# A change to a kernel

A Trainium2 kernel in Tile. Each change is traced through the code before it is run; then its result is given, and at the end why.

## The inputs

From the reference program:

~~~python
D_MODEL = 1024
BATCH = 1
SEQ = 256
DEPTH = 2
CHUNK = 64
Q_BLOCK = 128
RMS_EPS = 1e-6
SUBLN_EPS = 1e-5
D_MIX = D_MODEL
D_FF = 4 * D_MODEL
DA_WIDTH = D_MIX // 4
DA_V = 64
DA_HEADS = DA_WIDTH // DA_V
DA_QK = DA_V // 2
MLA_WIDTH = D_MIX // 4
MLA_V = 64
MLA_HEADS = MLA_WIDTH // MLA_V
MLA_NOPE = 64
MLA_ROPE = 32
MLA_Q_LORA = D_MODEL // 4
MLA_KV_LORA = D_MODEL // 8
ROPE_THETA = 10000.0
SSM_WIDTH = D_MIX - DA_WIDTH - MLA_WIDTH
SSM_HEAD_DIM = 64
SSM_HEADS = SSM_WIDTH // SSM_HEAD_DIM
SSM_GROUPS = 2
SSM_STATE = 64
CONV_WIDTH = 4
CONV_CH = SSM_WIDTH + 2 * SSM_GROUPS * SSM_STATE
IN_SIZES = (DA_WIDTH, DA_WIDTH, DA_WIDTH, MLA_Q_LORA, MLA_KV_LORA, MLA_ROPE, SSM_WIDTH, CONV_CH, SSM_HEADS)
D_IN = sum(IN_SIZES)
DEPTH_2 = 1
HEAD_DIM = 64
D_RWKV = D_MODEL // 2
RWKV_HEADS = D_RWKV // HEAD_DIM
DECAY_LORA = 64
ICL_LORA = 64
GATE_LORA = 128
RWKV_GN_EPS = 64e-5
D_MOBA = D_MODEL // 2
MOBA_HEADS = D_MOBA // HEAD_DIM
MOBA_BLOCK = 256
MOBA_TOPK = 3
def setup_inputs(seed=0):
    out = dict(first_inputs(seed))
    for name, value in second_inputs(seed + 1).items():
        if name != "x":
            out[name + "_2"] = value
    return out
def setup_inputs(seed=0):
    import zlib
    import numpy as np
    out = dict(_drawn_inputs(seed))
    spreads = {}
    factors = {'diff_lambda': 4.063,
     'diff_subln_g': 149.075,
     'mla_q_norm_g': 31.306,
     'mla_kv_norm_g': 28.959,
     'conv_b': 3.45,
     'ssm_norm_g': 118.792,
     'rwkv_w2_2': 4.917,
     'rwkv_a0_2': 6.912,
     'rwkv_k_k_2': 4.683,
     'rwkv_k_a_2': 3.62,
     'rwkv_ln_w_2': 4.846,
     'rwkv_ln_b_2': 8.0,
     'ssm_a_re_2': 200.0,
     'ssm_glu_b_2': 22.533,
     'gate_b_2': 4.346,
     'router_group_b_2': 8.0,
     'router_expert_b_2': 20.848,
     'ln2_b_2': 2.735,
     'ssm_a_im_2': 32.008,
     'ssm_b_re_2': 37.88,
     'ssm_b_im_2': 44.027,
     'ssm_c_re_2': 37.696,
     'ssm_c_im_2': 38.648,
     'ssm_log_dt_2': 32.568}
    for name, (base, spread) in spreads.items():
        noise = np.random.default_rng([zlib.crc32(name.encode()), seed]).standard_normal(out[name].shape)
        drawn = base * np.exp(spread * noise) if base else spread * noise
        out[name] = jnp.asarray(drawn.astype(out[name].dtype))
    for name, factor in factors.items():
        out[name] = (out[name] * factor).astype(out[name].dtype)
    return out
~~~

## The kernel

This version passes the check below. Parts that the changes do not touch are left out, as marked.

~~~python
import math
from contextlib import ExitStack, contextmanager
from itertools import chain, zip_longest
import numpy as np
import concourse.bass as bass
import concourse.tile as tile
from concourse import mybir
import concourse._compat as _compat
def _quiet(msg, *args, **kwargs):
    kwargs.pop("level", None)
_compat.warn_once_per_call_stack = _quiet
_compat.log.warn_once_per_call_stack = _quiet
# ... lines 13 to 25 left out
P = 128
T = 256
# ... lines 28 to 33 left out
def _consts():
# ... lines 35 to 38 left out
    c["ones"] = np.ones((P, P))
# ... lines 40 to 85 left out
_G0 = ["ident", "i8", "ones", "tri", "rep", "blk2", "invf", "rsg"]
# ... lines 87 to 91 left out
_G3B = ["stri", "ones"]
# ... lines 93 to 171 left out
def _unit(name, x):
    k = name[0]
    if k == "ada":
        _, l, j, h = name
        return _kmaj(x["w_ada"][l][h * T:(h + 1) * T, j * 1024:(j + 1) * 1024], _QUAD)
    if k == "in":
        _, l, what, s = name
# ... lines 179 to 187 left out
    if k == "av":
        _, l, h = name
        return _kmaj(x["w_in"][l][h * 512:(h + 1) * 512, 512:768])
    if k == "uq":
        _, l, s = name
# ... lines 193 to 199 left out
    if k in ("ukv", "ukvv"):
        _, l, s = name
# ... lines 202 to 240 left out
def _extra(x):
    e = {}
    for k in ("b", "c"):
        re, im = (x[f"ssm_{k}_{q}_2"][0] for q in ("re", "im"))
# ... lines 245 to 250 left out
class Prog:
# ... lines 252 to 266 left out
        self.after = False
# ... lines 268 to 290 left out
    def pt(self, shape, tag, dt=F32):
        return self.ps.tile(shape, dt, name="ps_" + tag, tag=tag, bufs=self.pb[tag])
    @contextmanager
    def inorder(self, what=2):
        o, self.ordered = self.ordered, what
        yield
        self.ordered = o
# ... lines 298 to 313 left out
    def mm(self, out, l, r, start=True, stop=True, **k):
        i = self.nc.tensor.matmul(out, l, r, start=start, stop=stop, **k)
        if self.after:
            self.after = False
            return self.tc.keep_in_program_order(i)
        return self.pin(i, 1)
    def tr(self, out, in_, p0=0):
        n = in_.shape[0]
        return self.pin(self.nc.tensor.transpose(out, in_, self.C("ident")[p0:p0 + n, p0:p0 + n]), 1)
    def C(self, name):
        g = _GOF[name]
        o, n = _OFF[g][0][name]
        return self.ct[g][:, o:o + n]
# ... lines 327 to 410 left out
        self.mm(out, lh, rh, start=start, stop=False, **k)
        self.mm(out, lh, rl, start=False, stop=False, **k)
        self.mm(out, ll, rh, start=False, stop=stop, **k)
# ... lines 414 to 422 left out
        ps = self.pt([P, T], "d")
# ... lines 424 to 427 left out
    def tokmajor(self, name, X, kt, n, per):
        xh, xl = X
        ps = [self.pt([P, n], "d") for _ in range(2)]
# ... lines 431 to 447 left out
    def rsqrt(self, pool, x, n, mul, add, floor=None):
# ... lines 449 to 459 left out
        for _ in range(3):
# ... lines 461 to 483 left out
    def start1(self, pool):
# ... lines 485 to 491 left out
        with self.inorder():
# ... lines 493 to 502 left out
    def ada(self, l, j):
# ... lines 504 to 506 left out
        ps = self.pt([P, T], "d")
        for k in range(8):
            if k % 2 == 0:
                raw = self.unit(("ada", l, j, k // 2), 2048)
            for q in range(4):
                o = k % 2 * 1024 + q * T
                self.mm(ps[32 * q:32 * q + 32], self.cond[:, k:k + 1].to_broadcast([P, 32]), raw[:, o:o + T],
                        start=(k == 0), stop=(k == 7), skip_group_check=True)
        del raw
        self.after = True
# ... lines 517 to 532 left out
    def adasum(self):
        self.adacopy()
        for g, _ in self.adal:
            next(g, None)
        self.adal = []
    def adas(self, n):
        for _ in range(n):
# ... lines 540 to 547 left out
    def filler(self, n, every):
        for _ in range(n):
            self.adas(1)
            for _ in range(every):
                yield
    def rope(self, pool):
        nc, g = self.nc, self.l01b
        pi = self.sb(pool, [P, T], "posi", I32)
        I = self.I["positions"]
        nc.gpsimd.dma_start(pi, bass.AP(tensor=I.tensor, offset=I.offset, ap=[[0, P], [1, T]]))
        a = self.sb(pool, [P, T], "rpa")
        self.tc.keep_in_program_order(nc.vector.tensor_copy(a, pi))
        self.ts(a, a, self.C("invf"), None, OP.mult)
        r = self.sb(pool, [P, T], "rpr")
        self.reduce_angle(pool, r, a, [P, T])
        self.cosT = self.sb(g, [P, T], "cosT")
        self.sinT = self.sb(g, [P, T], "sinT")
        self.sincos(pool, self.sinT, self.cosT, r, [P, T])
        self.ts(self.sinT, self.sinT, self.C("rsg"), None, OP.mult)
    def reduce_angle(self, pool, r, a, shape, tag="rd_k", k=None):
        if k is None:
            k = self.sb(pool, shape, tag)
        self.ts(k, a, 1.0 / TWO_PI, 12582912.0, OP.mult, OP.add)
        self.ts(k, k, 12582912.0, None, OP.subtract)
        c1 = 6.28125
        c2 = float(np.float32(1.93500518798828125e-3))
        c3 = TWO_PI - c1 - c2
        self.stt(r, k, -c1, a, OP.mult, OP.add)
        self.stt(r, k, -c2, r, OP.mult, OP.add)
        self.stt(r, k, -c3, r, OP.mult, OP.add)
        pf = float(np.nextafter(np.float32(math.pi), np.float32(0)))
        self.ts(r, r, pf, -pf, OP.min, OP.max)
    def sincos(self, pool, s, c, r, shape, tag="rd_k"):
        ab = self.sb(pool, shape, tag)
        self.stt(ab, r, -1.0, r, OP.mult, OP.max)
        self.act(s, r, AF.Sin)
        self.act(c, ab, AF.Sin, bias=self.eps[:, 0:1], scale=-1.0)
    def sumsq_cols(self, ps, sq, k, last):
        for i in range(2):
            self.mm(ps[:, i:i + 1], sq[:, i * P:(i + 1) * P], self.C("ones")[:, 0:1],
                    start=(k == 0 and i == 0), stop=last, skip_group_check=True)
    def row_bcast(self, out, colap):
        self.tr(out, colap.to_broadcast([P, P]))
    def xsums(self, xT):
        ps = self.pt([P, 2], "o")
        sq = self.sb(self.xp, [P, 8, T], "xh")
        for m in range(4):
            c = slice(2 * m, 2 * m + 2)
            self.act(sq[:, c], xT[:, c], AF.Square)
            if m:
                self.tt(sq[:, 0:2], sq[:, 0:2], sq[:, c], OP.add)
        for k in range(2):
            self.sumsq_cols(ps, sq[:, k], k, k == 1)
        self.ts(self.sx, ps, 1.0, None, OP.mult)
        return self.rsqrt(self.l01, self.sx, 2, 1.0 / 1024, 1e-6)
    def rowsof(self, y):
        rp = self.pt([P, T], "o")
        for i in range(2):
            self.row_bcast(rp[:, i * P:(i + 1) * P], y[:, i:i + 1])
        return rp
    def gains(self, pool, l, j, after):
        A = self.sb(pool, [P, 8], "pn_B" if after else "pn_A")
        o = 24 * (j // 2) + 8
        if after:
            self.tt(A, self.mod[l][:, o + 8:o + 16], self.col(f"ng{l}{j}"), OP.mult)
        else:
            self.stt(A, self.mod[l][:, o:o + 8], 1.0, self.col(f"ng{l}{j}"), OP.add, OP.mult)
        return A
    def postnorm(self, pool, xT, acc, l, j, n=0, n1=None, n2=None, yB=None):
        B = self.gains(pool, l, j, True)
        sq = self.sb(self.xp, [P, 8, T], "xh")
        if yB is None:
            t = self.sb(self.xp, [P, 8, T], "xl")
            yB = [t[:, 0:4], t[:, 4:8]]
        ps = self.pt([P, 2], "o")
        for m in range(4):
            self.act(sq[:, 2 * m:2 * m + 2], acc[m], AF.Square)
            if 0 < m < 3:
                self.tt(sq[:, 0:2], sq[:, 0:2], sq[:, 2 * m:2 * m + 2], OP.add)
        for i, k in enumerate((6, 7, 0, 1)):
            self.sumsq_cols(ps, sq[:, k], i, i == 3)
        if n1:
            self.presplit(n1)
            self.presplit2(n1)
            self.presplit(n2)
        for k in range(8):
# ... lines 634 to 641 stand in the diff
        if part == 0:
            self.tt(y, y, rp[:, None, :].to_broadcast([P, 2, T]), OP.mult)
        else:
            self.tt(xT[:, c], y, xT[:, c], OP.add)
    def begin(self, xT, pre, l, j, U, sq, names, tags):
        y, _, yB = pre
        pre.clear()
        m = self.mod[l]
        o = 24 * (j // 2)
        A = self.gains(self.l01, l, j, False)
        uh, ul = U
        sh = m[:, o:o + 8]
        sh = sh[:, :, None].to_broadcast([P, 8, 2])
        self.act(uh[:, :, T:T + 2], sh)
        self.tt(ul[:, :, T:T + 2], sh, uh[:, :, T:T + 2].bitcast(F32), OP.subtract)
# ... lines 657 to 663 stand in the diff
            W = [self.pre.pop(nm) for nm in names[:2]]
        def strip(o, W, k, parts=(0, 1, 2)):
            c = slice(k * P, k * P + P)
            for i in parts:
                self.mm(o, W[i // 2][:, c], (uh, ul)[i % 2][:, k, 0:T + 2], start=(k == 0 and i == 0),
                        stop=(k == 7 and i == 2))
        for q in range(5):
            if q < 4 and y is not None:
                self.xstep(xT, yB, rp, q, 0)
            if q:
                for k in (2 * q - 2, 2 * q - 1):
                    self.stt(ul[:, k, 0:T], xT[:, k], A[:, k:k + 1], uh[:, k, 0:T].bitcast(F32), OP.mult, OP.subtract)
            if q < 4:
                if y is not None:
                    self.xstep(xT, yB, rp, q, 1)
                for k in (2 * q, 2 * q + 1):
                    self.act(uh[:, k, 0:T], xT[:, k], scale=A[:, k:k + 1])
                if y is not None:
                    self.act(sq[:, 2 * q:2 * q + 2], xT[:, 2 * q:2 * q + 2], AF.Square)
            if q:
                for k in (2 * q - 2, 2 * q - 1):
                    for i in range(2):
                        strip(ps[i], W[i], k)
        W = None
        cs = self.sb(self.l01, [P, 8], "pn_c")
        for i in range(2):
            self.act(cs[:, i:i + 1], ps[i][:, T:T + 1])
        if y is not None:
            self.presplit2(names[2])
            for q in range(1, 4):
                self.tt(sq[:, 0:2], sq[:, 0:2], sq[:, 2 * q:2 * q + 2], OP.add)
        rs = self.sb(self.l01, [P, T], "pn_r")
        y2 = self.y0
        for i, nm in enumerate(names[2:]):
            if i > 1:
                self.presplit2(nm)
            if i + 3 < len(names):
                self.presplit(names[i + 3])
                if i == 0:
                    self.presplit2(names[3])
            if i == min(2, len(names) - 3):
                self.act(rs, self.rowsof(y2))
            W = self.pre.pop(nm)
            p = self.pt([P, T + 2], tags[2 + i])
            for parts in ((0, 1), (2,)):
                for k in range(8):
                    strip(p, W, k, parts)
            ps.append(p)
            self.act(cs[:, 2 + i:3 + i], p[:, T:T + 1])
            if i == 0 and y is not None:
                so = self.pt([P, 2], "o")
                for k in range(2):
                    self.sumsq_cols(so, sq[:, k], k, k == 1)
                y2 = self.rsqrt(self.l01, so, 2, 1.0 / 1024, 1e-6)
            W = None
        def hprep(k, xh, xl, t):
            self.stt(t, xT[:, k], A[:, k:k + 1], rs, OP.mult, OP.mult)
            self.act(xh, t, AF.Identity, bias=m[:, o + k:o + k + 1])
            self.stt(xl, t, m[:, o + k:o + k + 1], xh.bitcast(F32), OP.add, OP.subtract)
        return list(zip(ps, [cs[:, i:i + 1] for i in range(8)])), rs, hprep
    def ustrip(self, v, name, X, rs):
        raw = self.unit(name, 8 * P)
        hi, lo = self.split(raw, 8 * P)
        ps = self.pt([P, T + 2], "d")
        for k in range(8):
            c = slice(k * P, (k + 1) * P)
            self.mm3(ps, hi[:, c], lo[:, c], X[0][:, k, 0:T + 2], X[1][:, k, 0:T + 2], k == 0, k == 7)
        return self.unorm(v, (ps, self.shift(ps)), rs)
    def shift(self, ps):
        c = self.sb(self.l01, [P, 1], "un_c", bufs=4)
        self.act(c, ps[:, T:T + 1])
        return c
    def unorm(self, v, ps, rs):
        self.tt(v, ps[0][:, 0:T], rs, OP.mult)
        self.act(v, v, AF.Identity, bias=ps[1])
        return v
    def soft(self, pool, sc, scale, e, sm, j):
        mx = self.sb(pool, [P, 2], "at_mx", bufs=4)
        self.nc.vector.tensor_reduce(mx[:, 0:1], sc[:, 0:P], axis=AX.X, op=OP.max)
        self.nc.vector.tensor_reduce(mx[:, 1:2], sc[:, P:384], axis=AX.X, op=OP.max)
# ... lines 744 to 786 left out
    def _mixer(self, pool, l, xT, pre, fill, n):
# ... lines 788 to 791 left out
        U = sb([P, 8, T + 2], "u", F32R), self.sb(self.xp, [P, 8, T + 2], "xh", F32R)
        names = [("cq", 0), ("cq", 1), ("ckv", 0), ("kr", 0), ("xbc", 0), ("xbc", 1)]
        first = [("in", l) + k for k in names]
        sq = sb([P, 8, T], "yh")
        up, rs, _ = self.begin(xT, pre, l, 0, U, sq, first, "sstddt")
        del sq
# ... lines 798 to 805 left out
        for s in range(3):
            sq = sb([P, T], "pn_t", bufs=4)
            self.act(sq, cq[:, s], AF.Square)
            o = 0 if s < 2 else 2
            for i in range(2):
                self.mm(psn[:, o + i:o + i + 1], sq[:, i * P:(i + 1) * P], self.C("ones")[:, 0:1],
                        start=(s == 0 and i == 0), stop=(s >= 1), skip_group_check=True)
        self.adasum()
        ps = strip(("kr", 0), sb([P, T], "pn_t", bufs=4))
# ... lines 815 to 820 left out
        rp = self.pt([P, 4, P], "o")
        for i in range(4):
            self.row_bcast(rp[:, i], y[:, i:i + 1])
        cqh = sb([P, 3, T], "cqh", F32R)
        cql = sb([P, 3, T], "cql", F32R)
        for s in range(3):
            t = sb([P, T], "pn_t", bufs=4)
            g = self.col(f"qg{l}", s) if s < 2 else self.col(f"kvg{l}", 0)
            rr = rp[:, 0:2] if s < 2 else rp[:, 2:4]
# ... lines 830 to 855 left out
        ps = self.strip(("uq", l, 2), Xq, kt=2)
        self.tt(qr, ps, self.cosT, OP.mult)
        ps = self.strip(("uq", l, 3), Xq, kt=2)
# ... lines 859 to 864 left out
        ps = self.tokmajor(("ukvv", l), Xk, 1, T, 1)
# ... lines 866 to 868 left out
        self.mm(krp, self.C("rep")[0:64], krt[0:64])
# ... lines 870 to 882 left out
        bias = self.row(f"dtb{l}")[:, None, :].to_broadcast([P, 2, 8])
# ... lines 884 to 897 left out
        self.stt(dtA, dt, -1.0, ea[:, None, :].to_broadcast([P, 2, 8]), OP.mult, OP.mult)
        self.act(dq[:, :, 32:40], dtA)
        cu = self.pt([P, 24], "t")
        for i in range(2):
            self.mm(cu[:, 8 * i:8 * i + 8], self.C("tri"), dtA[:, i], start=(i == 0), stop=True,
                    skip_group_check=True)
        self.mm(cu[:, 16:24], self.C("ones"), dtA[:, 0], start=False, stop=True, skip_group_check=True)
# ... lines 905 to 908 left out
        tri = self.C("tri")
        self.mm(pc[:, 0:P], dq[:, 0], tri, start=True, stop=True, skip_group_check=True)
        self.mm(pc[:, P:384], dq[:, 1], tri[:, None, :].to_broadcast([P, 2, P]), start=False, stop=True,
# ... lines 912 to 923 left out
        for i in range(2):
# ... lines 925 to 927 left out
            self.tt(xd[:, i], px, dt[:, i, :, None].to_broadcast([P, 8, 64]), OP.mult)
# ... lines 929 to 956 left out
        ps = [self.pt([P, T + 2], "d") for _ in range(2)]
# ... lines 958 to 971 left out
        ps = vp = None
# ... lines 973 to 997 left out
        for s in range(2):
            for i in range(2):
                j = i * 4 + 2 * s
                self.mm(pns[:, j:j + 2], nsq[:, s, i * P:(i + 1) * P], self.C("blk2"),
# ... lines 1002 to 1004 left out
        nc.vector.tensor_copy(yb, y[:, :, None].to_broadcast([P, 8, 64]))
        rp = self.pt([P, 2, T], "t")
        for i in range(2):
            for s in range(2):
                j = i * 4 + 2 * s
                self.tr(rp[:, s, i * P:(i + 1) * P], yb[:, j:j + 2].rearrange("p a b -> p (a b)"))
        for s in range(2):
            t = sb([P, T], "pn_t", bufs=4)
            self.stt(t, oa[:, s], sg[:, 0:1], rp[:, s], OP.mult, OP.mult)
# ... lines 1014 to 1023 left out
        for s in range(4):
            po = self.pt([P, T], "o")
            for a in range(2):
# ... lines 1027 to 1029 left out
                self.mm(pe, self.i8[0:40, h:h + 1].to_broadcast([40, P]), cs, start=True, stop=False,
# ... lines 1031 to 1046 left out
        for s in range(4):
            g = s // 2
            for i in range(2):
                self.mm(pns[:, 2 * g + i:2 * g + i + 1], nsq[:, s, i * P:(i + 1) * P], self.C("ones")[:, 0:1],
# ... lines 1051 to 1058 left out
        rp = self.pt([P, 4, P], "o")
        for i in range(4):
            self.row_bcast(rp[:, i], y[:, i:i + 1])
        for s in range(4):
            t = sb([P, T], "pn_t", bufs=4)
            self.stt(t, yc[:, s], self.col(f"ssmg{l}", s),
                     rp[:, 2 * (s // 2):2 * (s // 2) + 2].rearrange("p a b -> p (a b)"), OP.mult, OP.mult)
# ... lines 1066 to 1076 left out
    def mlp(self, l, xT, pre, fill, n=0, up=None, yB=None):
        with self.pool(f"mlp{l}") as pool, self.psum(f"pf{l}", d=2, q=4, o=2):
# ... lines 1079 to 1108 left out
            for j in range(31):
                act(j)
                if j == 1:
                    acc = [self.pt([P, 2, T], "q") for _ in range(4)]
# ... lines 1113 to 1125 left out
            for _ in fill:
# ... lines 1127 to 1140 left out
            if l:
                return self.postnorm(pool, xT, acc, l, 3, n, yB=yB())
# ... lines 1143 to 1145 left out
    def plainsplit(self, xT, pre):
        y, _, yB = pre
        pre.clear()
        del _
        xh, xl = (self.sb(self.xp, [P, 8, T], k, F32R) for k in ("xh", "xl"))
        rp = self.rowsof(y)
        for q in range(5):
            if q < 4:
                self.xstep(xT, yB, rp, q, 0)
                self.xstep(xT, yB, rp, q, 1)
# ... lines 1156 to 1175 left out
    def s5_prep(self, pool, sx, dp):
# ... lines 1177 to 1215 left out
        b32 = lambda a: a[:, :, None].to_broadcast([P, 32, 32])
        self.tt(sinR, b32(th8), self.C("pos32")[:, None, :].to_broadcast([P, 32, 32]), OP.mult)
# ... lines 1218 to 1228 left out
        self.ts(sinR, sinR, self.C("s5sg"), None, OP.mult)
        yield
        self.tt(self.d0, b32(mg[:, 8]), self.C("s5c0")[:, None, :].to_broadcast([P, 32, 32]), OP.mult)
# ... lines 1232 to 1246 left out
        idt = self.C("ident")
# ... lines 1248 to 1250 left out
        sg = self.C("s5sg")
        v3 = lambda a: a.rearrange("p (g h) -> p g h", h=16)
        bc = lambda a: a[:, :, None].to_broadcast([P, 32, 16])
# ... lines 1254 to 1276 left out
        for q in range(4):
# ... lines 1278 to 1286 left out
            for a in range(2):
                self.stt(ks[:, a, 0:16], self.C("i16"), self.col("s5d", 2 * q + a), ks[:, a, 0:16], OP.mult, OP.add)
# ... lines 1289 to 1291 left out
        for q in range(4):
            gs = slice(8 * q, 8 * q + 8)
            b8 = lambda a: a[:, gs, None].to_broadcast([P, 8, 16])
# ... lines 1295 to 1322 left out
        ps = self.tokmajor(("tm2", 3328), X, 8, 512, 2)
# ... lines 1324 to 1408 left out
        ps = self.tokmajor(("tm2", 2816), X, 8, 512, 2)
# ... lines 1410 to 1463 left out
    def rwkv_front(self, pool, tmp, pr, start):
# ... lines 1465 to 1479 left out
        for s2 in range(2):
# ... lines 1481 to 1483 left out
            sq = sb([P, T], "sq")
            self.act(sq, kk2[:, s2], AF.Square)
            for i in range(2):
                j = i * 4 + 2 * s2
                self.mm(pns[:, j:j + 2], sq[:, i * P:(i + 1) * P], self.C("blk2"),
# ... lines 1489 to 1497 left out
        nc.vector.tensor_copy(yb, y[:, :, None].to_broadcast([P, 8, 64]))
        rp = self.pt([P, 2, T], "o")
        for i in range(2):
            for s2 in range(2):
                j = i * 4 + 2 * s2
                self.tr(rp[:, s2, i * P:(i + 1) * P], yb[:, j:j + 2].rearrange("p a b -> p (a b)"))
        for s2 in range(2):
# ... lines 1505 to 1521 left out
            nc.vector.tensor_tensor_scan(L, self.C("scan0"), lw, 0.0, OP.mult, OP.add)
# ... lines 1523 to 1529 left out
            self.tt(kn, kk2[:, s2], rp[:, s2], OP.mult)
# ... lines 1531 to 1544 left out
            self.mm(ps, self.C("bones"), t)
# ... lines 1546 to 1548 left out
    def rwkv_inverse(self, keep, pool, pr):
# ... lines 1550 to 1553 left out
        wm = self.C("wmask")
        lev = self.C("wlev").rearrange("p (a b) -> p a b", b=64)
        NT, DT = sb([P, 8, 64], "NT"), sb([P, 8, 64], "DT")
        MS = sk([P, 2, 2, 4, P], "MS")
        for j in range(2):
            r = slice(64 * j, 64 * j + 64)
            for s2 in range(2):
# ... lines 1561 to 1567 left out
                self.tt(f(MS[:, s2, j]), f(ps), wm[:, None, :].to_broadcast([P, 2, 256]), OP.mult)
# ... lines 1569 to 1576 left out
        lv = lambda m: lev[:, m][:, None, :].to_broadcast([P, 8, 64])
        D = sk([P, 2, 2, 2, 64], "D_")
        for q in range(2):
            h = slice(64 * q, 64 * q + 64)
            for j in range(2):
                ms = MS[h, :, j].rearrange("p s (cp q) n -> p s cp q n", q=2)[:, :, :, q,
                                                                               64 - 64 * q:128 - 64 * q]
                self.tt(D[h, j], ms, lev[h, 0][:, None, None, :].to_broadcast([64, 2, 2, 64]), OP.mult)
# ... lines 1585 to 1597 left out
        ps = self.pt([P, 8, 64], self.alt())
# ... lines 1599 to 1602 left out
    def rwkv_chunks(self, pool, thp, pr, y_):
# ... lines 1604 to 1638 left out
        ps = self.prod(D.rearrange("p a b c d -> p (a b c) d"), Xx)
# ... lines 1640 to 1649 left out
        py = self.pt([P, 2, T], "o")
# ... lines 1651 to 1699 left out
        for s2 in range(2):
            ysb = self.sb(pool, [P, T], "sq", bufs=3)
            self.act(ysb, py[:, s2])
            ps = self.pt([P, T], "t")
            self.mm(ps, self.C("center"), ysb)
            nc.vector.tensor_copy(ycs[:, s2], ps)
            sq = self.sb(pool, [P, T], "sq", bufs=3)
            self.act(sq, ps, AF.Square)
            for i in range(2):
                j = i * 4 + 2 * s2
                self.mm(pns[:, j:j + 2], sq[:, i * P:(i + 1) * P], self.C("blk2"),
# ... lines 1711 to 1714 left out
        nc.vector.tensor_copy(yb, y[:, :, None].to_broadcast([P, 8, 64]))
        rp = self.pt([P, 2, T], "s")
        for i in range(2):
            for s2 in range(2):
                j = i * 4 + 2 * s2
                self.tr(rp[:, s2, i * P:(i + 1) * P], yb[:, j:j + 2].rearrange("p a b -> p (a b)"))
        for s2 in range(2):
            s = 2 * pr + s2
            t = self.sb(pool, [P, T], "sq", bufs=3)
            self.stt(t, ycs[:, s2], self.col("ln_w", s), rp[:, s2], OP.mult, OP.mult)
# ... lines 1725 to 1727 left out
        ps = self.strip(("in2", 3840 + 1024 * i + P * m), X)
        self.act(t, ps, AF.Tanh, bias=self.hgb[:, 8 * i + m:8 * i + m + 1], scale=0.5)
# ... lines 1730 to 1735 left out
        ps = self.strip(("upx", i, m), y, kt=4)
# ... lines 1737 to 1745 left out
    def fill(self, n):
        for _ in range(n):
            with self.later(175):
                next(self.bg, None)
    def merge2(self, pool, ya, xT):
# ... lines 1751 to 1753 left out
        self.ts(ai, self.C("ident"), ALPHA, None, OP.mult)
        acc = [[self.pt([P, 512], "q") for _ in range(2)] for _ in range(2)]
# ... lines 1756 to 1796 left out
    def router(self, keep):
        rt = self.rt
        rc, c = self.sb(keep, [P, 8, 36], "rc"), self.sb(keep, [P, 36], "rb")
        self.tt(rc, rt, self.col("ln1w")[:, :, None].to_broadcast([P, 8, 36]), OP.mult)
        ps = self.pt([P, 2, 36], "t")
        for k in range(8):
            self.mm(ps[:, 0], self.C("ones"), rc[:, k], start=(k == 0), stop=(k == 7), skip_group_check=True)
        for k in range(8):
            self.mm(ps[:, 1], self.col("ln1b", k).to_broadcast([P, P]), rt[:, k], start=False, stop=(k == 7),
                    skip_group_check=True)
        self.stt(rc, ps[:, 0][:, None, :].to_broadcast([P, 8, 36]), -1.0 / 1024, rc, OP.mult, OP.add)
        self.tt(c, ps[:, 1], self.row("rb"), OP.add)
        self.rc, self.rcb = rc, c
    def norm1(self, pool, thp, keep, z):
# ... lines 1811 to 1835 left out
        lg = [self.pt([P, 36], "d") for _ in range(2)]
# ... lines 1837 to 1852 left out
    def route(self, pool, ps, y):
# ... lines 1854 to 1858 left out
        d4, d32 = self.C("desc4"), self.C("desc32")
# ... lines 1860 to 1866 left out
        for i, c in two:
# ... lines 1868 to 1872 left out
            self.stt(f(es[:, i]), gn[:, i, :, None].to_broadcast([P, 4, 8]), -NEG, f(lg[:, i, 4:36]), OP.mult, OP.add)
# ... lines 1874 to 1882 left out
        ps = self.pt([P, 3, 32], "d")
# ... lines 1884 to 1886 left out
        self.mm(ps[:, 1], self.B("ones"), sel[:, 0], start=False, **k)
        rk = sb([P, 2, 32], "rk")
        self.stt(rk, ps[:, 0:2], 1.0, sel, OP.add, OP.mult)
        self.mm(ps[:, 2], self.B("ones"), sel[:, 0], start=False, **k)
        self.mm(ps[:, 2], self.B("ones"), sel[:, 1], start=False, **k)
# ... lines 1892 to 1912 left out
    def onehot(self, out, rk, i, e0, n):
        self.tt(out, self.C("iota64")[:, None, :].to_broadcast([P, n, 64]),
                rk[:, i, e0:e0 + n, None].to_broadcast([P, n, 64]), OP.is_equal)
    def experts(self, pool, thp, x2, x2h, x2l, rk, weights, acc, rd):
# ... lines 1917 to 1970 left out
        def back(p):
            a, (oh, _, ws) = p % 2, G[p // 2]
# ... lines 1973 to 2010 left out
        for _ in first:
            pass
        ai = sb([P, P], "aid")
        self.ts(ai, self.C("ident"), ALPHA, None, OP.mult)
# ... lines 2015 to 2045 left out
    def overflow(self, pool, rd, x2, cnt, z):
        nc, tc = self.nc, self.tc
        n = nc.values_load(cnt[0:1, 0:1], min_val=0, max_val=T)
        with tc.If(n > 64):
            with tc.For_i(0, 16, 1) as p:
              for e in range(2):
# ... lines 2052 to 2056 left out
                for r in range(1, 4):
                    self.ts(c[:, 0:2], c[:, 0:2], -64.0, None, OP.add)
                    oh = self.sb(pool, [P, 2, 64], "ov_oh")
                    for i in range(2):
                        self.tt(oh[:, i], self.C("iota64"), c[:, i:i + 1].to_broadcast([P, 64]), OP.is_equal)
# ... lines 2062 to 2099 left out
    def run(self, out):
        tc, nc, pool = self.tc, self.nc, self.pool
        with tc.tile_pool(name="dram", bufs=1, space=DRAM) as dp:
# ... lines 2103 to 2105 left out
            with pool("ring") as self.ring, pool("wp") as self.wp:
# ... lines 2107 to 2109 left out
                with pool("rp") as q:
                    self.rope(q)
                self.i8 = self.sb(self.l01b, [P, 8], "i8", F32R)
                self.act(self.i8, self.C("i8"))
# ... lines 2114 to 2125 left out
                with pool("s5t") as s5t:
                    with pool("s5x") as sx:
                        half = lambda: [self.sb(sx, [P, 4, T], k) for k in ("s5rb", "s5rc")]
                        pre = self.mlp(1, xT, pre, self.s5_prep(s5t, sx, dp), up=s5t, yB=half)
# ... lines 2130 to 2145 left out
            with pool("ring") as self.ring, pool("wp") as self.wp:
                with self.psum("pb", d=2, s=2, t=2, o=2), ExitStack() as c2:
# ... lines 2148 to 2167 left out
                    with pool("rwf") as q:
                        st = self.rwkv_start(rw, q, X)
                        for _ in self.rwkv_front(rw, q, 0, st):
# ... lines 2171 to 2175 left out
                        with pool("rwi") as p:
                            for _ in self.rwkv_inverse(keep[0], p, 0):
                                pass
                        for _ in front:
                            pass
                    keep.append(c2.enter_context(pool("rwk1", "left")))
                    with pool("rwi") as p, pool("rwb") as q:
                        for _ in zip_longest(self.rwkv_inverse(keep[1], p, 1), self.rwkv_chunks(q, thp, 0, ya)):
                            self.fill(1)
                    with pool("rwb") as q:
                        for _ in self.rwkv_chunks(q, thp, 1, ya):
# ... lines 2187 to 2205 left out
    def moe(self, keep, thp, x2, xh, xl, route, dp, out):
# ... lines 2207 to 2209 left out
        with self.psum("pe", q=4, d=1, y=2, a=1):
            z = [[self.pt([P, 512], "q") for _ in range(2)] for _ in range(2)]
# ... lines 2212 to 2241 left out
def kernel(**inputs):
# ... lines 2243 to 2248 left out
    arrays["cols"] = cat([cols[k] for k, _ in _COLN])
    arrays["rows"] = np.ascontiguousarray(np.concatenate([rows[k] for k, _ in _ROWN])[None])
# ... lines 2251 to 2264 left out
~~~

## The check

Each version is built for the chip and then run in the instruction-level simulator with its race detector on. The run must end, and the outputs must be finite and agree with the reference within bounds. A version can fail by a data race, a semaphore race, a deadlock, NaN or inf, wrong values, a read of memory that it has not written, or a refusal by the build. The simulator fills memory that was never written with NaN and refuses most reads of bytes that still belong to an earlier tile. Tile gives a tile its slot at its first write; tiles of one tag take their slots in the order in which the code first writes them, while other ready work may be reordered; a deadlock over slots is found when the kernel is built.

## Change 1, to the kernel above

~~~diff
--- before.py
+++ after.py
@@ -634,8 +634,14 @@
             self.act(yB[k // 4][:, k % 4], acc[k // 2][:, k % 2], scale=B[:, k:k + 1])
         for _ in range(n):
             self.nextada()
+        self.hold(self.C("ones"), sq[:, 1], 4)
         self.adacopy()
         return [self.rsqrt(self.l01, ps, 2, 1.0 / 1024, 1e-6), sq, yB]
+    def hold(self, l, r, n):
+        ps = self.pt([P, T], "d")
+        with self.inorder(1):
+            for _ in range(n):
+                self.mm(ps, l, r, skip_group_check=True)
     def xstep(self, xT, yB, rp, q, part):
         c = slice(2 * q, 2 * q + 2)
         y = yB[q // 2][:, 2 * (q % 2):2 * (q % 2) + 2]
@@ -657,7 +663,9 @@
         ps = [self.pt([P, T + 2], t) for t in tags[:2]]
         if y is not None:
             W = [self.pre.pop(nm) for nm in names[:2]]
-            rp = self.rowsof(y)
+            with self.inorder(1):
+                rp = self.rowsof(y)
+            self.hold(y[:, 0:1].to_broadcast([P, P]), yB[1][:, 3], 6)
         else:
             for nm in names[:3]:
                 self.presplit2(nm)
~~~

### Trace

1. The hunks in order.
- Hunk 1a, `postnorm`: adds `self.hold(self.C("ones"), sq[:, 1], 4)` before `adacopy()`. It reads `sq` (tag "xh") and takes a PSUM tile of tag "d".
- Hunk 1b: new `hold`, with `ps = self.pt([P, T], "d")` and n matmuls under `inorder(1)`. Nothing reads `ps`.
- Hunk 2, `begin`: `rowsof(y)` (tag "o") goes under `inorder(1)`, then `hold(y[:, 0:1].to_broadcast([P, P]), yB[1][:, 3], 6)`, with another "d" tile.

2. Operands in `postnorm`. Stationary `ones` is [128,128]. Moving `sq[:, 1]` is [128,256], written by `act(sq[:, 0:2], acc[0], Square)` at m=0 and updated by the adds at m=1,2. Output is 256 × 4 B = 1 KiB, half a bank. `mm` defaults to `start=True, stop=True`, so each of the 4 matmuls overwrites. The tile is live alone in its bank, so no other group's bits are cleared.

3. Operands in `begin`. `y` is the SBUF result of `rsqrt`. A broadcast stationary is SBUF data with the partition in dim 0 and a later step of 0, which stays inside the row. `yB[1][:, 3]` is written at k=7 of `postnorm` (`k // 4 = 1`, `k % 4 = 3`). `xstep` q=3 later scales `yB[1][:, 2:4]` in place; Tile orders that write after the 6 reads, which precede all strips and depend on none. All values are finite and the result is discarded.

4. Does `pre.clear()` remove `yB`? The unpacking `y, _, yB = pre` comes first and keeps it. Where a mixer comes next, the "xh" tile of `postnorm` is last read by the `postnorm` hold, before `U`'s "xh" tile is written in that phase.

5. Does the "d" tile of the `postnorm` hold get a slot? The pool has `d=2`. `self.nextada()` may open an `ada` tile of tag "d" just before. That generator sets `self.after = True` after its 8 × 4 matmuls; its copy and sum come in `adacopy()` and `adasum()`, partly left out. With one pending ada tile the hold takes the second slot. With two pending, the hold would wait for a slot that only `adacopy` frees; `adacopy` runs on another engine and needs only the ada matmuls, unless pinned by lines left out. The values of `n` are left out. No cycle is shown.

6. The flag `self.after`: if set when `hold` runs, the first hold matmul consumes it and gets `keep_in_program_order`. The later matmul that formerly took it is then only pinned. That changes ordering on TensorE, not data dependencies, which Tile tracks per tile.

7. Does the `begin` hold collide with `ps`? In `_mixer` the tags are "sstddt": `ps[0]`, `ps[1]` are "s", then "t", "d", "d", "t". The hold tile is first written before any strip and is released after its sixth matmul, having no reader. Strips i=1 and i=2 then take the two "d" slots. A pending ada tile held until `adasum()` after `begin` would already have met those two strips in the passing code; the hold adds only a short earlier use needing one slot.

8. In `mlp` the pool is `d=2, q=4, o=2`, and the `tags` given to `begin` are left out. Suppose `tags[:2]` were "dd". The `tile()` calls for `ps` come before the hold's, but a slot is given at first write. Writing order is hold (6 matmuls), then `strip(ps[0])`, `strip(ps[1])` at q=1. The hold takes slot 0, `ps[0]` slot 1, and `ps[1]` slot 0 after release. The release depends on the hold's own matmuls only, which wait on `y` and `yB`, both finished in `postnorm`. This closes without a cycle.

9. Order under `inorder(1)`: the two transposes of `rowsof` need `y` and an "o" slot. The "o" tile of `postnorm` is freed by `rsqrt`, which needs the `sumsq_cols` matmuls, written before both holds. Chain: sums, hold (4), rsqrt, transposes, hold (6), strips. It follows program order throughout. `pin` is left out.

10. Bank reuse. A later matmul into the hold's slot follows writes by TensorE only, all from row tile 0 with K=128. The Trainium skill, "TensorE: Matmul & The Clock Gate", states that matmuls start and end in program order. Readers of the slot's earlier tile are covered by its release. Tag "d" exists in the printed pools that use `strip` and `ada`; no bank count grows.

11. Weighing. Operands are written, legal and finite, and nothing consumes the held output. The riskiest new access is the first hold matmul taking a "d" slot, beside pending ada tiles or `ps` in `begin`. It is closed by allocation at first write and by `self.mm(ps, l, r, skip_group_check=True)` being the tile's only use. A slot deadlock through unseen lines remains possible but is not shown. The forecast is a pass.

Verdict before the run: it passes the check (chance of passing: 76 in 100).

### Result

The version passed the check. It also gave the right result on a Trainium2 chip.

## Why change 1 passed

A near version read memory that it had not written, or went out of bounds:

~~~text
RuntimeError: Attempt to read data for sbuf tensor yh_4663 (id: 621) accessed memory that's potentially conflicting with
  - yh_506 (line 281, 
~~~

From that version to this one:

~~~diff
--- before.py
+++ after.py
@@ -666,5 +666,5 @@
             with self.inorder(1):
                 rp = self.rowsof(y)
-            self.hold(y[:, 0:1].to_broadcast([P, P]), sq[:, 7], 6)
+            self.hold(y[:, 0:1].to_broadcast([P, P]), yB[1][:, 3], 6)
         else:
             for nm in names[:3]:
~~~

The weakest place is the moving operand of the new `hold` in `begin`. Nothing reads the hold's output, but its 6 matmuls read SBUF, so those bytes must already belong to the named tile. The rule is in the check above: Tile gives a tile its slot at its first write, and the simulator refuses most reads of bytes that still belong to an earlier tile.

`yB[1][:, 3]` meets it. In `postnorm`, `self.act(yB[k // 4][:, k % 4], ...)` writes it at k=7, and Tile places the in-place `xstep` write at q=3 (`yB[1][:, 2:4]`) after the reads.

The near version read `sq[:, 7]`. Inside `begin`, `sq` is the argument, and in `_mixer`'s call that is not the written `sq` of `postnorm`. `_mixer` passes a fresh `sq = sb([P, 8, T], "yh")`. Its first write is `self.act(sq[:, 2 * q:2 * q + 2], ..., AF.Square)` in the loop below the hold, and column 7 comes only at q=3. The message names this: a read of `yh_4663` conflicting with `yh_506`, likely an earlier "yh" tile that still owns those bytes.

The passing version reads `sq` in `begin` only after those squares. On a chip the near version would likely multiply stale bytes into an unread tile (not run).

The trace in hindsight. Step 3 decided it, tracing `yB[1][:, 3]` to its write at k=7; step 2 did the same for `sq[:, 1]`, written at m=0.

Step 4's "last read by the `postnorm` hold" agrees with the printed lines for the case where a mixer comes next.

Steps 5, 6, 8 and 9 rested on left-out lines: the values of `n`, `adacopy`, the `tags` from `mlp`, and `pin`. The successful build settles the slot deadlock left open in steps 5, 8 and 11. Step 11 ranked the "d" slot as riskiest; the near version broke at the operand read.

To carry over. When matmuls with an unread output are added as filler, trace each operand to a write under that same tile before the first read, and check whether a name such as `sq` means a fresh tile in the function where it is now used.
